# A change to a kernel

A Trainium2 kernel in raw Bass. Each change is traced through the code before it is run; then its result is given, and at the end why.

## The inputs

From the reference program:

~~~python
D_MODEL = 1024
BATCH = 1
SEQ = 512
DEPTH = 1
CHUNK = 64
Q_BLOCK = 128
DA_HEADS = 4
DA_HEAD_DIM = 64
DA_WIDTH = DA_HEADS * 2 * DA_HEAD_DIM
SB_HEADS = 8
SB_HEAD_DIM = 64
SB_WIDTH = SB_HEADS * SB_HEAD_DIM
MIX_WIDTH = DA_WIDTH + SB_WIDTH
IN_WIDTH = 3 * DA_WIDTH + 3 * SB_WIDTH
REL_BUCKETS = 32
REL_MAX_DIST = 128
N_GROUPS = 4
EXPERTS_PER_GROUP = 8
N_EXPERTS = N_GROUPS * EXPERTS_PER_GROUP
TOP_K = 2
EXPERT_HIDDEN = 512
MOE_BLOCK = 256
EPS = 1e-6
CTX_LEN = 256
GRID_W = 64
FOURIER_GROUPS = 4
FOURIER_GROUP_DIM = 128
FOURIER_WIDTH = FOURIER_GROUPS * FOURIER_GROUP_DIM
MLA_HEADS = 8
QK_NOPE_DIM = 64
QK_ROPE_DIM = 32
V_HEAD_DIM = 64
Q_LORA_RANK = 256
KV_LORA_RANK = 128
MIX_WIDTH_2 = FOURIER_WIDTH + MLA_HEADS * V_HEAD_DIM
KV_COL = FOURIER_WIDTH + Q_LORA_RANK
IN_WIDTH_2 = FOURIER_WIDTH + Q_LORA_RANK + KV_LORA_RANK + QK_ROPE_DIM
D_FF = -(-8 * D_MODEL // (3 * 256)) * 256
ROPE_BASE = 10000.0
NORM_EPS = 1e-6
_drawn_inputs = setup_inputs
def setup_inputs(seed=0):
    out = dict(first_inputs(seed))
    for name, value in second_inputs(seed + 1).items():
        if name != "x":
            out[name + "_2"] = value
    return out
def setup_inputs(seed=0):
    import zlib
    import numpy as np
    out = dict(_drawn_inputs(seed))
    spreads = {}
    factors = {'qn_g': 2.677,
     'kn_g': 3.153,
     'lam_q1': 62.068,
     'sb_out_g': 2.824,
     'b_router_g': 53.608,
     'b_router_e': 6.544,
     'ctx_2': 3.155,
     'g_q_a_2': 8.0,
     'g_kv_a_2': 2.978,
     'lam_k2': 2.77,
     'subln_g': 4.071,
     'g_ffn': 2.86,
     'b_ada_2': 3.83,
     'g_post_mix_2': 4.877,
     'g_pre_ffn_2': 3.261,
     'g_post_ffn_2': 4.54}
    for name, (base, spread) in spreads.items():
        noise = np.random.default_rng([zlib.crc32(name.encode()), seed]).standard_normal(out[name].shape)
        drawn = base * np.exp(spread * noise) if base else spread * noise
        out[name] = __import__('jax').numpy.asarray(drawn.astype(out[name].dtype))
    for name, factor in factors.items():
        out[name] = (out[name] * factor).astype(out[name].dtype)
    return out
~~~

## The kernel

This version passes the check below. Parts that the changes do not touch are left out, as marked.

~~~python
from contextlib import ExitStack
import numpy as np
import concourse.bass as bass
from concourse import mybir
F32 = mybir.dt.float32
F32R = mybir.dt.float32r
SBUF_BYTES = 229376
I32 = mybir.dt.int32
ALU = mybir.AluOpType
ACT = mybir.ActivationFunctionType
AX = mybir.AxisListType.X
EPS = 1e-6
NSLOT = 5
SLOT = 4096
CAP = 64
NE = 32
NOVF = 15
NTILE = NE + NOVF
NEG = -1e30
LN_EXP = 6
N_PARAM = 927
EARLY = 3
C_ID, C_BLK, C_ONE, C_NTRI, C_NONE, C_STRI, C_REV, C_IOTA, C_IE, C_THR, C_PERM, C_I99, C_THH, C_FOLD, C_END = (
    0, 128, 256, 384, 512, 640, 768, 896, 1024, 1056, 1064, 1192, 1200, 1208, 1272)
def flat(x):
    for y in x:
        if y is None:
            continue
        if isinstance(y, list):
            yield from flat(y)
        else:
            yield y
class Queue:
    def __init__(self, sem):
        self.sem, self.n, self.items = sem, 0, []
    def op(self, fn, *after):
        self.n += 1
        self.items.append((fn, list(flat(after)), self.sem, 1))
        return (self.sem, self.n)
    def dma(self, line, fn, *after):
        line.n += 16
        self.items.append((fn, list(flat(after)), line.sem, 16))
        return (line.sem, line.n)
    def raw(self, fn):
        self.items.append((fn, None, None, 0))
    def run(self, eng):
        seen = {}
        for fn, after, sem, by in self.items:
            if after is None:
                fn(eng)
                continue
            for s, v in after:
                if seen.get(s, 0) < v:
                    eng.wait_ge(s, v)
                    seen[s] = v
            fn(eng).then_inc(sem, by)
class Line:
    def __init__(self, sem):
        self.sem, self.n = sem, 0
def program(nc, I, out):
    ctx = ExitStack()
    with ctx:
        body(nc, ctx, I, out)
def body(nc, ctx, I, out):
    base, end = {}, [-(-(SBUF_BYTES - nc.sbuf_bytes_remaining) // 32) * 32]
    def sb(name, shape, dt=F32):
        base[name] = end[0]
        end[0] += -(-4 * int(np.prod(shape[1:])) // 32) * 32
        assert end[0] <= SBUF_BYTES
        return nc.alloc_sbuf_tensor_at(name, shape, dt, offset=base[name])
    def again(name, shape, on, at=0):
        return nc.alloc_sbuf_tensor_at(name, shape, F32R, offset=base[on] + 4 * at)
    def sem(name):
        return ctx.enter_context(nc.semaphore(name))
    nline = [0]
    def line():
        nline[0] += 1
        return Line(sem(f"d{nline[0]}"))
    def DUMP(name, ap, *after):
        if DBG is None:
            return
        d = nc.dram_tensor("dbg_" + name, tuple(ap.shape), F32, kind="ExternalOutput").ap()
        l_ = line()
        DBG.append(name)
        G.dma(l_, lambda e: e.dma_start(d, ap), *after)
    PE, V, A, G, SP = (Queue(sem(n)) for n in ("pe", "dve", "act", "pool", "sp"))
    ring = sb("ring", [128, NSLOT, SLOT])
    X = sb("X", [128, 4, 1024])
    B1 = sb("B1", [128, 4096])
    B23 = sb("B23", [128, 12288])
    B2, B3 = B23[:, 0:4096], B23[:, 4096:12288]
    TO = sb("TO", [128, 4096])
    TMP = sb("TMP", [128, 4096])
    CST = sb("CST", [128, C_END])
    PRM = sb("PRM", [128, N_PARAM + 320])
    LW = sb("LW", [128, 512])
    SMI = sb("SMI", [128, 12], I32)
    ps = ctx.enter_context(nc.psum_tensor("ps", [128, 8, 512], F32))
    psf = ps[:, :, :].rearrange("p b n -> p (b n)")
    P = [ps[:, b, :] for b in range(8)]
    free = [None] * 8
    ydram = nc.dram_tensor("yslots", (NTILE * CAP, 1024), F32, kind="Internal").ap()
    bdram = nc.dram_tensor("biasrow", (4, 640), F32, kind="Internal").ap()
# ... lines 104 to 117 left out
    def prm(n):
        at[0] += n
        assert at[0] <= N_PARAM + 320
        return PRM[:, at[0] - n:at[0]]
# ... lines 122 to 128 left out
    WR = prm(512).rearrange("p (c n) -> p c n", c=8)
    RB = prm(4)[0:32, :]
    assert at[0] == N_PARAM
    MOD = prm(96).rearrange("p (k r) -> p k r", r=2)
# ... lines 133 to 141 left out
    S = prm(8).rearrange("p (j t) -> p j t", j=2)
# ... lines 143 to 146 left out
    items, arrive, released, where, before = [], [], {}, [], []
    def kview(w, c0, c1):
        return w[:, c0:c1].rearrange("(c p) n -> p c n", p=128)
    def item(*parts):
        items.append(parts)
# ... lines 152 to 165 left out
    def slot_at(i, lo, hi):
        k = where[i]
        return ring[:, k, lo:hi] if k < NSLOT else (B3[:, 0:4096], B3[:, 4096:8192], TO)[k - NSLOT][:, lo:hi]
    def slot(i, n, cols, at=0):
        return slot_at(i, at, at + n * cols).rearrange("p (c n) -> p c n", c=n)
    def issue(i, after):
        ln = slotline[where[i]]
        for off, n, cols, src in items[i]:
            dst = slot(i, n, cols, off)
            t = SP.dma(ln, lambda e, dst=dst, src=src: e.dma_start(dst, src), after)
        arrive.append(t)
    def release(i, tok):
        released[i] = tok
        more()
    held, later_than = set(), []
    def more():
        while len(arrive) < len(items):
            i = len(arrive)
            j = before[i] if before[i] is not None else -where[i]
            if j not in released or i in held:
                return
            issue(i, [released[j], later_than])
# ... lines 188 to 190 left out
    I_ADA = len(items)
    for b in range(12):
        item((0, 8, 512, kview(I["w_ada_2"][0], 512 * b, 512 * b + 512)))
    I_WO = len(items)
    for h in range(2):
        item((0, 8, 512, kview(I["w_o"][0], 512 * h, 512 * h + 512)))
    I_EXP = len(items)
# ... lines 198 to 206 left out
    I_OUT = len(items)
    for h in range(2):
        item((0, 8, 512, kview(I["w_out_2"][0], 512 * h, 512 * h + 512)))
    I_GU = len(items)
# ... lines 211 to 213 left out
    I_DN = len(items)
# ... lines 215 to 228 left out
    OHB = TMP[0:32, 3072:3712]
    tbias = A.dma(lb, lambda e: e.dma_start(OHB, I["OHB"]))
    def ln_exp_table():
        A.raw(lambda e: e.add_instruction(mybir.InstLoadActFuncSet(
            name=nc.get_next_instruction_name(), engine=e.engine, act_func_set_id=LN_EXP, ins=[], outs=[])))
    def rstd(dst, src, n, *after):
        t = A.op(lambda e: e.activation(dst, src, ACT.Ln, scale=1.0 / n, bias=epsc[0:src.shape[0], :]), *after, teps)
        return A.op(lambda e: e.activation(dst, dst, ACT.Exp, scale=-0.5), t)
    teps = V.op(lambda e: e.memset(epsc, EPS))
    ln_exp_table()
    def transposes(b, pieces, *after):
        def go(e):
            for o, s in pieces:
                last = e.transpose(o, s, ident[0:s.shape[0], 0:s.shape[0]])
            return last
        return PE.op(go, *after)
    def mms(seq, *after):
        def go(e):
            for o, l, r, st, sp in seq:
                last = e.matmul(o, l, r, start=st, stop=sp, skip_group_check=True)
            return last
        return PE.op(go, *after)
    def acc(o, pairs):
        n = len(pairs)
        return [(o, l, r, k == 0, k == n - 1) for k, (l, r) in enumerate(pairs)]
    def halves(high, low, src, *after):
        th = A.op(lambda e: e.activation(high, src, ACT.Copy), *after)
        return V.op(lambda e: e.tensor_tensor(low, src, high, ALU.subtract), th)
    def scaled_halves(high, low, src, scale, *after):
        th = A.op(lambda e: e.activation(high, src, ACT.Identity, scale=scale), *after)
        return V.op(lambda e: e.scalar_tensor_tensor(out=low, in0=src, scalar=scale, in1=high, op0=ALU.mult, op1=ALU.subtract), th)
    def three(o, lh, ll, rh, rl, first, last):
        return [(o, lh, rh, first, False), (o, lh, rl, False, False), (o, ll, rh, False, last)]
    nb = [0]
    def bank():
        nb[0] = (nb[0] + 1) % 8
        return nb[0]
    def row_stats(src, junk, after):
        res = []
        for t in range(len(after)):
            u = A.op(lambda e, t=t: e.activation(junk, src[:, t, :], ACT.Square, accum_out=ss[:, t:t + 1]), after[t], res[-1:])
            res.append(rstd(rs[:, t:t + 1], ss[:, t:t + 1], 1024, u))
        return res
    def rows_to_cols(src, dst, after, scale, bias=None):
# ... lines 273 to 287 left out
    def scale_rows(dst, src, t, *after):
        return [A.op(lambda e, k=k: e.activation(dst[:, k, :], src[:, k, :], ACT.Identity, scale=rs[:, k:k + 1]), t[k], *after) if k % 2 else
                V.op(lambda e, k=k: e.tensor_scalar(dst[:, k, :], src[:, k, :], rs[:, k:k + 1], None, ALU.mult), t[k], *after)
                for k in range(4)]
    def by_chunk(seq, chunks, *after):
        n = len(seq) // len(chunks)
        for c, tok in enumerate(chunks):
            t = mms(seq[n * c:n * c + n], tok, *after)
        return t
# ... lines 297 to 301 left out
    TBR = [TMP[:, a:a + 512] for a in (0, 512, 3072, 3584)]
# ... lines 303 to 308 left out
    free[b0], free[b1] = t0, t1
# ... lines 310 to 315 left out
    HH, HL = (again(n, [128, 8, 512], o) for n, o in (("HH", "B23"), ("HL", "TO")))
# ... lines 317 to 320 left out
    QX = ring[:, 4, :].rearrange("p (s m n) -> p s m n", s=2, m=4)
    dq1, sq1 = QX[:, 0], QX[:, 1]
    tz = [G.op(lambda e, z=z: e.memset(z, 0.0)) for z in (dq[64:128], dq1[0:64], sq[64:128], sq1[0:64])]
    hold, hold_n = {}, [0]
    def col_norm(dst, src, b, n, ind, gain, after, gready, tmp=TMP[:, 1024:3072], nb=None):
        k = hold_n[0] = 1 - hold_n[0]
        w = src.shape[1]
        sqr, den = ((TO[:, 0:512], LW[:, 0:512]) if tmp is None else
                    (tmp[:, 1024 * k + 512 * j:1024 * k + 512 * j + w] for j in range(2)))
        t = A.op(lambda e: e.activation(sqr, src, ACT.Square), after, hold.get(k))
        b2 = bank() if nb is None else nb
        t = mms([(P[b2][:, 0:w], ind, sqr, True, True)], t, free[b2])
        t = A.op(lambda e: e.activation(den, P[b2][:, 0:w], ACT.Ln, scale=1.0 / n, bias=epsc), t, hold.get(k), teps)
        free[b2] = t
        t = A.op(lambda e: e.activation(den, den, ACT.Exp, scale=-0.5), t)
        dsts = dst if isinstance(dst, list) else [dst]
        w_ = 128 // len(dsts)
        for j, d in enumerate(dsts):
            r = slice(w_ * j, w_ * j + w_)
            t = V.op(lambda e, d=d, r=r: e.scalar_tensor_tensor(out=d[r], in0=src[r], scalar=gain[r], in1=den[r], op0=ALU.mult,
                                                                op1=ALU.mult), t, gready)
        hold[k] = t
        if b is not None:
            free[b] = t
        return t
    UH, UL = ([again(f"{n}{k}", [128, 1024], "ring", SLOT * 3 + 2048 * k + a) for k in range(2)] for n, a in (("UH", 0), ("UL", 1024)))
    free_u = [None, None]
    def split_u(bufs, n, src, *after):
        hi, lo = (w[n % 2][:, :].rearrange("p (c n) -> p c n", c=src.shape[1]) for w in bufs)
        return hi, lo, halves(hi, lo, src, free_u[n % 2], *after)
    def cols_done(name, m, b, t):
        if name == "sk":
            free[b] = V.op(lambda e: e.tensor_copy(sk[:, m, :], P[b]), t, tbr)
        elif name == "sq":
            for j, d in enumerate((sq, sq1)):
                r = slice(64 * j, 64 * j + 64)
                u = A.op(lambda e, d=d, r=r: e.activation(d[r, m, :], P[b][r, :], ACT.Copy, scale=0.125), t)
            free[b] = u
        else:
            col_norm([dq[:, m, :], dq1[:, m, :]] if name == "dq" else dk[:, m, :], P[b], b, 64, blk,
                     qg if name == "dq" else kg, t, tqg)
        ready[name].append(free[b])
    def proj_unit(n):
        name, u = names[n // 4], n % 4
        w = slot(n // 4, 8, 512)
        res = split_u((UH, UL), n, w[:, :, 128 * u:128 * u + 128] if name[1] != "v" else w[:, 2 * u:2 * u + 2, :], arrive[n // 4])
        if u == 3:
            release(n // 4, res[2])
        return res
    names = ["dq", "dk", "dv", "sq", "sk", "sv"]
    ready.update({name: [] for name in names})
    ready["dq"] += tz
    ready["sq"] += tz
    thT = []
    for c in range(8):
        if c == 2:
            ahead = proj_unit(0)
        b = bank()
        t = transposes(b, [(P[b][:, 128 * k:128 * k + 128], xn[:, k, 128 * c:128 * c + 128]) for k in range(4)], tx, free[b], tcst)
        free[b] = scaled_halves(HH[:, c, :], HL[:, c, :], P[b], g_attn[:, c:c + 1], t, tprm)
        thT.append(free[b])
    CS = LW[:, 0:256].rearrange("p (k r) -> p k r", r=32)
    ce = small[:, 0:16].rearrange("p (k r) -> p k r", r=2)
    t = A.op(lambda e: e.activation(ce, cc, ACT.Exp, scale=-1.0), tprm)
    t = V.op(lambda e: e.tensor_scalar(ce, ce, 1.0, None, ALU.add), t)
    t = V.op(lambda e: e.reciprocal(ce, ce), t)
    t1 = V.op(lambda e: e.memset(CS, 0.0))
    tCS = V.op(lambda e: e.tensor_tensor(CS[:, :, 0:2], cc, ce, ALU.mult), t, t1)
    AD = [B1[:, 2048 + 512 * g:2560 + 512 * g] for g in range(3)] + [B2[:, 2048 + 512 * g:2560 + 512 * g] for g in range(3)]
    free_ad, tm, adb, adt = [None] * 6, [], {}, {}
    def ada_buffer(b):
        return b if b < EARLY else 3 + b % 3
    def ada(b, on, *after):
        w = slot(I_ADA + b, 8, 512)
        t = mms([(P[on][32 * (c % 4):32 * (c % 4) + 32, :], CS[:, c, :], w[:, c, :], c < 4, c >= 4) for c in range(8)],
                tCS, arrive[I_ADA + b], free[on])
        release(I_ADA + b, t)
        k = ada_buffer(b)
        free[on] = free_ad[k] = V.op(lambda e: e.tensor_copy(AD[k], P[on]), t, free_ad[k], *after)
    def ada_cols(b, on):
        k = ada_buffer(b)
        t = transposes(on, [(P[on][:, 128 * j:128 * j + 128], AD[k][:, 128 * j:128 * j + 128]) for j in range(4)], free_ad[k], free[on])
        free_ad[k] = t
        v = P[on].rearrange("p (j g r) -> p j r g", j=4, g=4)[:, :, 0:2, :]
        m = MOD[:, 4 * b:4 * b + 4, :]
        free[on] = V.op(lambda e: e.tensor_reduce(m, v, AX, ALU.add), t)
        tm.append(V.op(lambda e: e.tensor_tensor(m, m, bada[:, 4 * b:4 * b + 4].unsqueeze(2).to_broadcast([128, 4, 2]), ALU.add),
                       free[on], tprm))
    later = None
    lz = line()
    early = {18: 0, 21: 1, 22: 2}
    for n in range(24):
        name, u = names[n // 4], n % 4
        if 4 <= n < 4 + NOVF:
            tzero = A.dma(lz, lambda e, n=n: e.dma_start(
                ydram[CAP * (NE + n - 4):CAP * (NE + n - 3), :].rearrange("p (m n) -> p m n", m=2), dq[64:128, 0:2, :]), tz)
        hi, lo, t = ahead
        if name[1] != "v":
            b = bank()
            t = by_chunk([x for c in range(8) for x in three(P[b], hi[:, c, :], lo[:, c, :], HH[:, c, :], HL[:, c, :], c == 0, c == 7)],
                         thT if n == 0 else [thT], t, free[b])
        else:
            if u == 0:
                vb = [bank() for _ in range(4)]
            t = mms([x for k in range(4) for c in range(2) for x in three(
                P[vb[k]], HH[:, 2 * u + c, 128 * k:128 * k + 128], HL[:, 2 * u + c, 128 * k:128 * k + 128], hi[:, c, :], lo[:, c, :],
                u == 0 and c == 0, u == 3 and c == 1)], thT, t, [free[b] for b in vb] if u == 0 else None)
        free_u[n % 2] = t
        if n - 1 in early:
            ada_cols(early[n - 1], bank())
        if n < 23:
            ahead = proj_unit(n + 1)
        if later:
            cols_done(*later)
        later = (name, u, b, t) if name[1] != "v" else None
        if n in early:
            ada(early[n], bank(), thT)
        if name[1] == "v" and u == 3:
            dst = dv if name == "dv" else sv
            for k, b in enumerate(vb):
                free[b] = A.op(lambda e, b=b, k=k, dst=dst: e.activation(dst[:, k, :], P[b], ACT.Copy), t, free_ad[0:3])
                ready[name].append(free[b])
    tproj = t
    TB = TO[:, 0:2048].rearrange("p (h n) -> p h n", h=4)
    OD = TO[:, 2048:4096].rearrange("p (t n) -> p t n", t=4)
    tTB = []
    for h in range(4):
        b = bank()
        t2 = mms([(P[b], rev, TBR[h], True, True)], tTBR, free[b], tcst)
        free[b] = V.op(lambda e, h=h, b=b: e.tensor_copy(TB[:, h, :], P[b]), t2)
        tTB.append(free[b])
    tTB.append(V.op(lambda e: e.memset(TB[0:64, :, 448:512], NEG), tTB))
    lj = LW[:, 256:320]
    tl = []
    for j in range(2):
        tl.append(V.op(lambda e, j=j: e.tensor_tensor_reduce(
            lj, lam[:, 128 * j:128 * j + 64], lam[:, 128 * j + 64:128 * j + 128], 1.0, 0.0,
            ALU.mult, ALU.add, lt[:, j:j + 1]), tprm, tl))
    t = A.op(lambda e: e.activation(lt[:, 2:4], lt[:, 0:2], ACT.Exp), tl)
    t = V.op(lambda e: e.tensor_tensor(nlam, lt[:, 3:4], lt[:, 2:3], ALU.subtract), t)
    tlam = V.op(lambda e: e.tensor_scalar(nlam, nlam, -0.2, None, ALU.add), t)
    tslg = V.op(lambda e: e.tensor_scalar(slg, slg, 0.8, None, ALU.mult), tprm)
    E = [[TMP[:, 1024 * k + 512 * j:1024 * k + 512 * j + 512] for j in range(2)] for k in range(3)]
    WT = [TMP[:, 3072 + 512 * k:3584 + 512 * k] for k in range(2)]
    free_e, free_wt = [None] * 3, [None, None]
    q_items = [(qt, h) for qt in (3, 2, 1, 0) for h in range(4)]
    negm, expd, wdone, odone = {}, {}, {}, []
    def da_scores(i):
        qt, h = q_items[i]
        W = 128 * qt + 128
        k, p = i % 3, 2 * (i % 2)
        t = mms([(P[p + j][:, 0:W], (dq, dq1)[j][:, h, 128 * qt:128 * qt + 128], dk[:, h, 0:W], True, True) for j in range(2)],
                ready["dq"], ready["dk"], free[p], free[p + 1])
        m2, n2 = mx[:, 2 * k:2 * k + 2], nm[:, 2 * k:2 * k + 2]
        tj = []
        for j in range(2):
            u = V.op(lambda e, j=j: e.tensor_tensor_reduce(
                E[k][j][:, 0:W], P[p + j][:, 0:W], TB[:, h, 512 - W:512], 1.0, -3e38, ALU.add, ALU.max, m2[:, j:j + 1]),
                t, tTB, free_e[k], tl)
            free[p + j] = u
            tj.append(u)
        u = V.op(lambda e: e.tensor_scalar(n2, m2, -1.0, None, ALU.mult), tj)
        negm[i] = u
    def da_exp(i):
        qt, h = q_items[i]
        W = 128 * qt + 128
        k = i % 3
        n2, z2 = nm[:, 2 * k:2 * k + 2], zz[:, 2 * k:2 * k + 2]
        expd[i] = [A.op(lambda e, j=j: e.activation(E[k][j][:, 0:W], E[k][j][:, 0:W], ACT.Exp, bias=n2[:, j:j + 1],
                                                    accum_out=z2[:, j:j + 1]), negm[i]) for j in range(2)]
    def da_norm(i):
        qt, h = q_items[i]
        W = 128 * qt + 128
        k = i % 3
        z2, r2 = zz[:, 2 * k:2 * k + 2], rz[:, 2 * k:2 * k + 2]
        u = V.op(lambda e: e.reciprocal(r2, z2), expd[i])
        u1 = V.op(lambda e: e.tensor_scalar(r2[:, 1:2], r2[:, 1:2], nlam, None, ALU.mult), u, tlam)
        u2 = V.op(lambda e: e.tensor_scalar(E[k][0][:, 0:W], E[k][0][:, 0:W], r2[:, 0:1], None, ALU.mult), u)
        wdone[i] = V.op(lambda e: e.scalar_tensor_tensor(out=E[k][0][:, 0:W], in0=E[k][1][:, 0:W], scalar=r2[:, 1:2],
                                                         in1=E[k][0][:, 0:W], op0=ALU.mult, op1=ALU.add), u1, u2)
    def da_turn(i):
        qt, h = q_items[i]
        W = 128 * qt + 128
        k, w = i % 3, i % 2
        t = transposes(4, [(P[4][:, 128 * c:128 * c + 128], E[k][0][:, 128 * c:128 * c + 128]) for c in range(qt + 1)],
                       wdone[i], free[4])
        free_e[k] = t
        free[4] = A.op(lambda e: e.activation(WT[w][:, 0:W], P[4][:, 0:W], ACT.Copy), t, free_wt[w])
    def da_out(i):
        qt, h = q_items[i]
        w, b = i % 2, 6 + qt % 2
        t = mms(acc(P[b][:, 128 * h:128 * h + 128],
                    [(WT[w][:, 128 * c:128 * c + 128], dv[:, c, 128 * h:128 * h + 128]) for c in range(qt + 1)]),
                free[4], free[b] if h == 0 else None, ready["dv"])
        free_wt[w] = t
        if h == 3:
            free[b] = A.op(lambda e: e.activation(OD[:, qt, :], P[b], ACT.Copy), t)
            odone.append(free[b])
    turns = list(range(9))
    for i in range(18):
        if i < 16:
            da_scores(i)
        if i >= 2:
            da_turn(i - 2)
        if i < 16:
            da_exp(i)
        if 1 <= i < 17:
            da_norm(i - 1)
        if i in turns:
            ada(EARLY + turns.index(i), 5, tTB)
        if i - 1 in turns:
            ada_cols(EARLY + turns.index(i - 1), 5)
        if i >= 2:
            da_out(i - 2)
    t = V.op(lambda e: e.tensor_scalar(Am, MOD[:, 8:16, :], 1.0, None, ALU.add), tm)
    tmod = [V.op(lambda e: e.tensor_tensor(Am, Am, g_pre.unsqueeze(2).to_broadcast([128, 8, 2]), ALU.mult), t)]
    t = V.op(lambda e: e.tensor_scalar(Af, MOD[:, 32:40, 0], 1.0, None, ALU.add), tm)
    tmod.append(V.op(lambda e: e.tensor_tensor(Af, Af, g_pref, ALU.mult), t))
    tmod.append(V.op(lambda e: e.tensor_tensor(GPm, MOD[:, 16:24, 0], g_post, ALU.mult), tm))
    tmod.append(V.op(lambda e: e.tensor_tensor(GPf, MOD[:, 40:48, 0], g_postf, ALU.mult), tm))
    oT = B2.rearrange("p (c n) -> p c n", c=8)
    LP = [TMP[:, 1280 * k:1280 * k + 1280] for k in range(2)]
    AE = [TMP[:, 2560:3840], B2[:, 0:1280], ring[:, 3, 2560:3840]]
    LH = [again("LH0", [128, 1280], "ring", SLOT * 3), again("LH1", [128, 1280], "B1")]
    LL = [again("LL0", [128, 1280], "ring", SLOT * 3 + 1280), again("LL1", [128, 1280], "TO", 512)]
    TRI = again("TRI", [128, 256], "ring", SLOT * 3 + 3840)
    ntr, nor = TRI[:, 0:128], TRI[:, 128:256]
    off = [0, 512, 896, 1152]
    grp = [(0, 512), (512, 896), (896, 1280)]
    after_da = [odone, tmod, wdone[15], free_e, free_wt, tproj]
    free_lp, free_ae, free_lh = [after_da] * 2, [after_da] * 3, [after_da] * 2
    ttri = V.op(lambda e: e.tensor_copy(TRI[:, :], CST[:, C_NTRI:C_NTRI + 256]), after_da)
    odv = TO[:, 2048:4096].rearrange("p (g n) -> p g n", n=128)
    jk = LW[:, 256:384]
    tss, tod = [tmod], []
    def od_norm(i):
        for g in range(4 * i, 4 * i + 4) if i < 4 else ():
            tss.append(V.op(lambda e, g=g: e.tensor_tensor_reduce(
                jk, odv[:, g, :], odv[:, g, :], 1.0, 0.0, ALU.mult, ALU.add, sso[:, g:g + 1]), odone, tss[-1:]))
        if i == 4:
            tss.append(rstd(rso, sso, 128, tss))
        elif i > 4:
            o = odv[:, 8 * (i - 5):8 * (i - 5) + 8, :]
            r = rso[:, 8 * (i - 5):8 * (i - 5) + 8].unsqueeze(2).to_broadcast([128, 8, 128])
            tod.append(V.op(lambda e: e.tensor_tensor(o, o, r, ALU.mult), tss))
    sbout = []
    zdone, ldone, sdone, adone = {}, {}, {}, {}
    def place(i, c):
        b = 3 * (i % 2) + min(c, 2)
        lo = 256 if c == 3 else 0
        return P[b][:, lo:lo + 512 - 128 * c]
    blocks = [[0], [1], [2, 3]]
    def select(d, t):
        return G.op(lambda e: e.affine_select(out=d, in_=d, compare_op=ALU.is_gt, fill=0.0, base=0,
                                              pattern=[[1, 128]], channel_multiplier=-1), t)
    def sb_z(i):
        m = i // 2
        for g in (2, 1, 0):
            zdone[i, g] = mms([(place(i, c), sk[:, m, 128 * c:128 * c + 128], (sq, sq1)[i % 2][:, m, 128 * c:512], c < 3, True)
                               for c in blocks[g]], ready["sq"], ready["sk"], free[3 * (i % 2) + g])
    def sb_log(i, g):
        k, (lo, hi) = i % 2, grp[g]
        src, d = P[3 * k + g][:, 0:hi - lo], LP[k][:, lo:hi]
        u = A.op(lambda e: e.activation(d, src, ACT.Abs), zdone[i, g], free_lp[k], after_da)
        u = A.op(lambda e: e.activation(d, d, ACT.Exp, scale=-1.0), u)
        u = A.op(lambda e: e.activation(d, d, ACT.Ln, bias=1.0), u)
        u = V.op(lambda e: e.scalar_tensor_tensor(out=d, in0=src, scalar=0.0, in1=d, op0=ALU.max, op1=ALU.add), u)
        us = [select(LP[k][:, off[c]:off[c] + 128], u) for c in blocks[g]]
        h, l = LH[k][:, lo:hi], LL[k][:, lo:hi]
        t = V.op(lambda e: e.tensor_copy(h, d), us, free_lh[k])
        ldone[i, g] = V.op(lambda e: e.tensor_tensor(l, d, h, ALU.subtract), t)
    def sb_sum(i):
        k = i % 2
        def add(o, tri, tri_r, d):
            n = 512 - 128 * d
            if n >= 256:
                return [(o, tri_r, x[k][:, off[d]:off[d] + n], False, True) for x in (LH, LL)]
            return [(o, tri, LP[k][:, off[d]:off[d] + n], False, True)]
        for g in (2, 1, 0):
            seq = []
            for c in blocks[g]:
                o = place(i, c)
                seq += add(o, ntri, ntr, c)
                for d in range(c + 1, 4):
                    seq += add(o[:, 128 * (d - c):512 - 128 * c], none, nor, d)
            sdone[i, g] = mms(seq, ldone[i, g], ttri)
        free_lp[k] = free_lh[k] = sdone[i, 0]
    def sb_exp(i, g):
        b, a, (lo, hi) = 3 * (i % 2) + g, i % 3, grp[g]
        d = AE[a][:, lo:hi]
        free[b] = A.op(lambda e: e.activation(d, P[b][:, 0:hi - lo], ACT.Exp), sdone[i, g], free_ae[a])
        adone.setdefault(i, []).extend([free[b]] + [select(AE[a][:, off[c]:off[c] + 128], free[b]) for c in blocks[g]])
    def sb_o(m):
        b = 6 + m % 2
        heads = (2 * m, 2 * m + 1)
        t = mms([(P[b][64 * j:64 * j + 64, 128 * c:512], sv[:, c, 64 * i:64 * i + 64], AE[i % 3][:, off[c]:off[c] + 512 - 128 * c],
                  c == 0, c == 3) for c in range(4) for j, i in enumerate(heads)], [adone[i] for i in heads], ready["sv"], free[b])
        for i in heads:
            free_ae[i % 3] = t
        free[b] = V.op(lambda e: e.tensor_copy(oT[:, 4 + m, :], P[b]), t)
        sbout.append(free[b])
    def sb_norm(m):
        hold.update({0: list(sb_hold), 1: list(sb_hold)})
        sbn.append(col_norm(oT[:, 4 + m, :], oT[:, 4 + m, :], None, 64, blk, sbg, sbout[m], tprm, None, 6 + m % 2))
        sb_hold.append(sbn[-1])
    toT = [None] * 8
    OH_, OL_ = (again(n, [128, 8, 512], "B23", 4096 + 4096 * k) for k, n in enumerate(("OH", "OL")))
    VH, VL = ([again(f"{n}{k}", [128, 1024], "B1", 2048 * k + a) for k in range(2)] for n, a in (("VH", 0), ("VL", 1024)))
    def wo_unit(n):
        h, u = n // 4, n % 4
        res = split_u((VH, VL), n, slot(I_WO + h, 8, 512)[:, 2 * u:2 * u + 2, :], arrive[I_WO + h])
        if u == 3:
            release(I_WO + h, res[2])
        return res
    def turn_od(m, b):
        t = transposes(b, [(P[b][:, 128 * k:128 * k + 128], OD[:, k, 128 * m:128 * m + 128]) for k in range(4)], tod, free[b])
        free[b] = scaled_halves(OH_[:, m, :], OL_[:, m, :], P[b], slg, t, tslg, tsb)
        toT[m] = free[b]
# ... lines 639 to 670 left out
    for n in range(8):
        h, u = n // 4, n % 4
        hi, lo, t = ahead
        if u == 0:
            vb = [4 * h + k for k in (2, 3, 0, 1)] if h else list(range(4))
        if n == 2:
            sb_norm(3)
# ... lines 678 to 698 left out
    D = TMP[:, 0:3584]
    release(-NSLOT - 1, [two, tx1])
    dat = [0]
    def tmp(*shape):
        n = int(np.prod(shape))
        v = D[:, dat[0]:dat[0] + n]
        dat[0] += n
        if len(shape) == 2:
            return v.rearrange("p (a b) -> p a b", a=shape[0])
        if len(shape) == 3:
            return v.rearrange("p (a b c) -> p a b c", a=shape[0], b=shape[1])
        return v
    def v(fn, *after):
        return V.op(fn, (V.sem, V.n), *after)
    def tt(o, a, b, op, *after):
        return v(lambda e: e.tensor_tensor(o, a, b, op), *after)
    def ts(o, a, s1, s2, op0, op1=None, *after):
        if op1 is None:
            return v(lambda e: e.tensor_scalar(o, a, s1, None, op0), *after)
        return v(lambda e: e.tensor_scalar(o, a, s1, s2, op0, op1), *after)
    def red(o, a, op):
        return v(lambda e: e.tensor_reduce(o, a, AX, op))
    def bc(a, n):
        return a.unsqueeze(len(a.shape)).to_broadcast(list(a.shape) + [n])
    def mid(a, n):
        return a.unsqueeze(1).to_broadcast([a.shape[0], n, a.shape[1]])
    b = bank()
    LT = TMP[:, 3584:4096]
# ... lines 727 to 732 left out
    L = tmp(4, 36)
# ... lines 734 to 736 left out
    free[b] = tt(L2, pl[:, :, 64:100], bc(rs, 36), ALU.mult)
# ... lines 738 to 740 left out
    def first_max(l, n, m):
        top, eq, oh = tmp(4), tmp(4, n), tmp(4, n)
        red(top, l, ALU.max)
        tt(eq, l, bc(top, n), ALU.is_equal)
        tt(eq, eq, mid(i99[:, 0:n], 4), ALU.mult)
        ix = tmp(4)
        red(ix, eq, ALU.min)
        tt(oh, mid(i99[:, 0:n], 4), bc(ix, n), ALU.is_equal)
        return top, oh
# ... lines 750 to 758 left out
    MM = tmp(2, 4, 32)
    for j, oh in enumerate((oh1, oh2)):
        tt(MM[:, j].rearrange("p t (g n) -> p t g n", g=4), oh.unsqueeze(2).to_broadcast([128, 4, 4, 8]), bc(goh, 8), ALU.mult)
    MS = tmp(4, 32)
# ... lines 763 to 777 left out
    def each(a):
        return a.unsqueeze(1).unsqueeze(1).to_broadcast([128, 2, 4, 32])
# ... lines 780 to 789 left out
    free[br] = v(lambda e: e.tensor_copy(cnt, P[br][:, 128:160]))
# ... lines 791 to 813 left out
    SI = SMI[:, 0:8].rearrange("p (j t) -> p j t", j=2)
# ... lines 815 to 818 left out
    OH = [B2[:, 512 * k:512 * k + 512].rearrange("p (t n) -> p t n", t=4) for k in range(2)]
    OHX = B2[:, 1024:1536].rearrange("p (t n) -> p t n", t=4)
    XT = [B2[:, 1536 + 1024 * k:2560 + 1024 * k].rearrange("p (c n) -> p c n", c=8) for k in range(2)]
    SL = TMP[0:64, 0:512]
    HG = [TMP[0:64, 512 + 512 * k:1024 + 512 * k] for k in range(2)]
    HT = [TMP[:, 1536 + 256 * k:1792 + 256 * k].rearrange("p (f n) -> p f n", f=4) for k in range(2)]
    YS = [TMP[:, 2048 + 512 * k:2560 + 512 * k] for k in range(2)]
# ... lines 826 to 830 left out
    def onehots(p):
        k = p % 2
        u = []
        for j, dst in ((0, OH[k]), (1, OHX)):
            u.append(V.op(lambda e, j=j, dst=dst: e.scalar_tensor_tensor(
                out=dst, in0=bc(S[:, j, :], 128), scalar=-128.0 * p, in1=mid(iota, 4), op0=ALU.add, op1=ALU.is_equal),
                start, free_oh[k], (V.sem, V.n)))
        return V.op(lambda e: e.tensor_tensor(OH[k], OH[k], OHX, ALU.add), u)
# ... lines 839 to 870 left out
        free[b] = V.op(lambda e: e.tensor_tensor(HG[k], P[b][0:64, :], SL, ALU.mult), u, free_hg[k])
        hgt[e_] = free[b]
    def turn(e_):
        k = e_ % 2
        t = transposes(4, [(P[4][:, 64 * f:64 * f + 64], HG[k][:, 128 * f:128 * f + 128]) for f in range(4)], hgt[e_], free[4])
        free_hg[k] = [t, hgt[e_]]
        free[4] = V.op(lambda e: e.tensor_copy(HT[k], P[4][:, 0:256].rearrange("p (f n) -> p f n", f=4)), t, free_ht[k])
# ... lines 878 to 889 left out
        free[b] = A.op(lambda e: e.activation(YS[k], P[b], ACT.Copy), t, free_ys[k], start)
# ... lines 891 to 896 left out
    def context():
        ln_exp_table()
        st, rt, u = sso[:, 0:2], rso[:, 0:2], [tcx, start]
        for k in range(2):
            u.append(A.op(lambda e, k=k: e.activation(TMP[:, 3072:4096], crows[:, k, :], ACT.Square, accum_out=st[:, k:k + 1]), u))
        t = rstd(rt, st, 1024, u)
        t = [V.op(lambda e, k=k: e.tensor_scalar(crows[:, k, :], crows[:, k, :], rt[:, k:k + 1], None, ALU.mult), t) for k in range(2)]
        tcs.extend(t)
    def context_cols(c):
        u = transposes(5, [(P[5][:, 256 * d + 128 * k:256 * d + 128 * k + 128], crows[:, k, 128 * (c + d):128 * (c + d) + 128])
                           for d in range(2) for k in range(2)], tcs, free[5])
        for d in range(2):
            free[5] = V.op(lambda e, d=d: e.tensor_scalar(
                hcT[:, c + d, :], P[5][:, 256 * d:256 * d + 256], Am[:, c + d, 1:2], MOD[:, c + d, 1:2], ALU.mult, ALU.add), u, tmod)
        thc.append(free[5])
# ... lines 912 to 935 left out
    WQ = slot(iw, 2, 768)
    WKV = slot_at(iw, 1536, 2560)
    WF = slot(iw, 4, 128, 2560)
    QB = [ring[0:96, 3, 512 * h:512 * h + 512] for h in range(8)]
    KB = [ring[0:96, 4, 768 * h:768 * h + 768] for h in range(5)] + [TO[0:96, 1024 + 768 * h:1792 + 768 * h] for h in range(3)]
    KR = KB[0][64:96, :]
# ... lines 942 to 944 left out
    def turned_keys(b, src):
        return [(P[b][32 * (c % 4):32 * (c % 4) + 32, 0:src.shape[2]], W1[:, c, 384:416], src[:, c, :], c < 4, c >= 4)
                for c in range(8)]
    def keys(m, lo, hi, src, *after):
        b = bank()
        t = mms([(P[b][:, 0:hi - lo], WKV[:, 128 * m:128 * m + 128], src, True, True)], *after, free[b])
        fr = []
        for j in range(2):
            d, sr = KB[2 * m + j][0:64, lo:hi], P[b][64 * j:64 * j + 64, 0:hi - lo]
            fr.append(A.op(lambda e, d=d, sr=sr: e.activation(d, sr, ACT.Copy), t) if j else V.op(lambda e, d=d, sr=sr: e.tensor_copy(d, sr), t))
        free[b] = fr
        tK.extend(fr)
# ... lines 957 to 961 left out
    free[bx1] = u = V.op(lambda e, bx1=bx1: e.tensor_copy(kraw_c, P[bx1][:, 0:256]), t1)
# ... lines 963 to 969 left out
    free[bx1] = tkr[0]
# ... lines 971 to 976 left out
    OX = [TMP[:, 256 * j:256 * j + 256].rearrange("p (t n) -> p t n", t=4) for j in range(2)]
    XX = TMP[:, 512:1024].rearrange("p (c n) -> p c n", c=8)
    SX, HX, YX = TMP[0:64, 1024:1536], TMP[0:64, 1536:2048], TMP[:, 2304:2816]
    TX = TMP[:, 2048:2304].rearrange("p (f n) -> p f n", f=4)
# ... lines 981 to 984 left out
    def passes(step):
        def go(e):
            n = e.alloc_register("passes")
            e.reg_load(n, SMI[0:1, 8:9])
            with e.If_ne(n, 0):
                with e.Fori(0, e.snap(n, min_val=1, max_val=NOVF)):
                    step(e)
        return go
# ... lines 993 to 1011 left out
        def step(ins):
            n[0] += 1
            ins.then_inc(lVc, 1)
            e.wait_ge(lVc, n[0])
# ... lines 1016 to 1059 left out
    def act_pass(e):
        e.wait_ge(goA, 1)
        e.sem_clear(goA)
        e.wait_ge(lP, 2)
        e.activation(SX, P[2][64:128, :], ACT.Silu).then_inc(lA, 1)
        e.wait_ge(lP, 4)
        e.activation(YX, P[6], ACT.Copy).then_inc(lA, 1)
# ... lines 1067 to 1071 left out
    GB = [B3[:, 1024 * k:1024 * k + 1024] for k in range(8)]
# ... lines 1073 to 1077 left out
    DR = [B2[:, 128 * k:128 * k + 128] for k in range(4)]
    thT = [[] for _ in range(8)]
    def turned_rows(k, banks, t):
        for c in range(8):
            b = banks[c // 4]
            o, d = P[b][:, 128 * (c % 4):128 * (c % 4) + 128], hT[:, c, 128 * k:128 * k + 128]
            sca, bia = Am[:, c, 0:1], MOD[:, c, 0:1]
            if c >= 4:
                u = A.op(lambda e, o=o, d=d, sca=sca, bia=bia: e.activation(d, o, ACT.Identity, scale=sca, bias=bia), t[c // 4])
            else:
                u = V.op(lambda e, o=o, d=d, sca=sca, bia=bia: e.tensor_scalar(d, o, sca, bia, ALU.mult, ALU.add), t[c // 4])
            thT[c].append(u)
            free[b] = u
    later = []
# ... lines 1092 to 1115 left out
    FT, FC = B3[:, 0:4096].rearrange("p (t n) -> p t n", t=4), B3[:, 4096:4352]
    Vv = B3[:, 4352:7424].rearrange("p (t n) -> p t n", t=6)
    KV = B3[:, 7424:7936]
# ... lines 1119 to 1130 left out
    for m in range(2):
        b = bank()
        bq.append(b)
        t = by_chunk(acc(P[b], [(W1[:, c, 128 * m:128 * m + 128], hT[:, c, :]) for c in range(8)]), [thT] if m else thT,
                     arrive[i1], free[b])
        u.append(A.op(lambda e, m=m, b=b: e.activation((sq0, sq1)[m], P[b], ACT.Square), t, thT))
    bl1, bl0 = bank(), bank()
    latent = acc(P[bl0], [(W1[:, c, 256:384], hT[:, c, :]) for c in range(8)])
    mms(latent[:4], thT, free[bl0])
    b = bank()
    t = mms([(P[b], ones, sq0, True, False), (P[b], ones, sq1, False, True)], u, free[b])
# ... lines 1142 to 1145 left out
        free[bq[m]] = V.op(lambda e, m=m: e.scalar_tensor_tensor(
            out=qa[:, m, :], in0=P[bq[m]], scalar=qag[:, m:m + 1], in1=den, op0=ALU.mult, op1=ALU.mult), t, tctx, tprm)
# ... lines 1148 to 1151 left out
    RT = LW[:, 0:512]
    wv = WKV[:, 512:1024]
    tV, tQ = [], []
    def queries(m, *on):
        b = bank()
        t = mms(acc(P[b], [(WQ[:, c, 128 * m:128 * m + 128], qa[:, c, :]) for c in range(2)]), tqa, arrive[iw], free[b])
        done = []
        for j, q in enumerate(on):
            d, sr = QB[2 * m + j][0:64, :], P[b][64 * j:64 * j + 64, :]
            done.append(V.op(lambda e, d=d, sr=sr: e.tensor_copy(d, sr), t) if q is V else
                        A.op(lambda e, d=d, sr=sr: e.activation(d, sr, ACT.Copy), t))
        free[b] = done
        tQ.extend(done)
    def positions(g):
        b = bank()
        t = mms(acc(P[b], [(WQ[:, c, 512 + 128 * g:640 + 128 * g], qa[:, c, :]) for c in range(2)]), tqa, arrive[iw], free[b])
        t = A.op(lambda e: e.activation(xr, P[b], ACT.Copy), t, tQ)
        u = V.op(lambda e: e.tensor_tensor(ur, P[b], RC, ALU.mult), t, tQ, tro)
        free[b] = [t, u]
        return t, u
    def turned(g, t, u):
        b = bank()
        t = mms([(P[b], perm, xr, True, True)], t, free[b])
        free[b] = V.op(lambda e: e.tensor_tensor(RT, P[b], RSn, ALU.mult), t, tQ, tkr)
        for h in range(4):
            r = slice(32 * h, 32 * h + 32)
            tQ.append(V.op(lambda e, h=4 * g + h, r=r: e.tensor_tensor(QB[h][64:96, :], ur[r], RT[r], ALU.add), u, free[b]))
    def values(k):
        b = bank()
        src = KVc[:, 128 * k:128 * k + 128] if k < 2 else KV[:, 128 * k - 256:128 * k - 128]
        t = mms([(P[b], src, wv, True, True)], tkvc if k < 2 else tkv, arrive[iw], free[b])
        free[b] = A.op(lambda e: e.activation(Vv[:, k, :], P[b], ACT.Copy), t, txo)
        tV.append(free[b])
# ... lines 1185 to 1212 left out
    DG = [B2[:, 2048 + 512 * n:2560 + 512 * n] for n in range(4)]
# ... lines 1214 to 1216 left out
    def spread(n):
        b = bank()
        t = mms([(P[b], ones, DG[n], True, True)], tdg[n], free[b])
        d = (gpm, gpf)[n // 2][:, 512 * (n % 2):512 * (n % 2) + 512]
        free[b] = V.op(lambda e: e.tensor_copy(d, P[b]), t, tQ, tK, tqa)
        tsp.append(free[b])
# ... lines 1223 to 1225 left out
    UT = [TMP[:, 0:512], TMP[:, 2048:2560]]
    AG, FS = TMP[:, 512:1536].rearrange("p (t n) -> p t n", t=4), TMP[:, 1536:2048]
    tut, free_ut, free_ag = {}, [ffree, ffree], [ffree]
    def four_in(g):
        b = bank()
        t = mms(acc(P[b], [(W0[:, c, 128 * g:128 * g + 128], hT[:, c, :]) for c in range(8)]), thT, arrive[i0], free[b])
        tut[g] = free[b] = A.op(lambda e: e.activation(UT[g % 2], P[b], ACT.Copy), t, free_ut[g % 2])
        return t
    def four_out(g, t):
        b = bank()
        t = mms([(P[b], WF[:, g, :], FS, True, True)], t, arrive[iw], free[b])
        free[b] = V.op(lambda e: e.tensor_copy(catT[:, g, :], P[b]), t, thT)
        tcat.append(free[b])
        return t
# ... lines 1240 to 1262 left out
    PT = [B[:, 0:3072].rearrange("p (k n) -> p k n", k=6) for B in (B1, B3)]
# ... lines 1264 to 1267 left out
    def mla_s(i):
        h, qt = i // 4, i % 4
        k, p = i % 3, 2 * (i % 2)
        o = psf[:, 512 * p:512 * p + 768]
        t = mms([(P[p], QB[h][:, 128 * qt:128 * qt + 128], KB[h][:, 0:512], True, True),
                 (P[p + 1][:, 0:256], QB[h][:, 128 * qt:128 * qt + 128], KB[h][:, 512:768], True, True)],
                tQ, tK, tkr, free[p], free[p + 1])
        m1, n1 = mx[:, k:k + 1], nm[:, k:k + 1]
        u = V.op(lambda e: e.tensor_reduce(m1, o, AX, ALU.max), t)
        u = V.op(lambda e: e.tensor_scalar(n1, m1, -sc, None, ALU.mult), u)
        nmax[i] = u
    def mla_e(i):
        k, p = i % 3, 2 * (i % 2)
        o, n1, z1 = psf[:, 512 * p:512 * p + 768], nm[:, k:k + 1], zz[:, k:k + 1]
        free[p] = free[p + 1] = A.op(lambda e: e.activation(E2[k], o, ACT.Exp, bias=n1, scale=sc, accum_out=z1),
                                     nmax[i], free_e[k], ffree)
    def mla_n(i):
        k = i % 3
        z1, r1 = zz[:, k:k + 1], rz[:, k:k + 1]
        u = V.op(lambda e: e.reciprocal(r1, z1), free[2 * (i % 2)])
        edone[i] = V.op(lambda e: e.tensor_scalar(E2[k], E2[k], r1, None, ALU.mult), u)
    def mla_t(i):
        h, qt, k = i // 4, i % 4, i % 3
        o = psf[:, 2048:2048 + 768]
        t = transposes(4, [(o[:, 128 * c:128 * c + 128], E2[k][:, 128 * c:128 * c + 128]) for c in range(6)],
                       edone[i], free[4], free[5])
        free_e[k] = t
        dst = PT[h % 2][:, :, 128 * qt:128 * qt + 128]
        free[4] = free[5] = A.op(lambda e: e.activation(dst, o.rearrange("p (c n) -> p c n", c=6), ACT.Copy), t, free_pt)
        tpt.append(free[4])
    def mla_o(m):
        b = 6 + m % 2
        t = mms([(P[b][64 * j:64 * j + 64, :], Vv[:, c, 64 * (2 * m + j):64 * (2 * m + j) + 64], PT[j][:, c, :], c == 0, c == 5)
                 for c in range(6) for j in range(2)], tpt, tV, free[b])
        free_pt[:] = [t]
        free[b] = V.op(lambda e: e.tensor_copy(catT[:, 4 + m, :], P[b]), t, thT)
        tcat.append(free[b])
    WO = [slot(I_OUT + h, 8, 512) for h in range(2)]
    for i in range(35):
# ... lines 1307 to 1317 left out
        if 1 <= i < 33:
            mla_n(i - 1)
    tatt = list(tcat)
    free_yt = []
    def gated(k, b, t, gp):
        y = psf[:, 512 * b:512 * b + 1024]
        u = A.op(lambda e: e.activation(junk, y, ACT.Square, accum_out=ss[:, k:k + 1]), t, tsp)
        u = rstd(rs[:, k:k + 1], ss[:, k:k + 1], 1024, u)
        yt = TMP[:, 1024:2048]
        u = V.op(lambda e: e.scalar_tensor_tensor(out=yt, in0=y, scalar=rs[:, k:k + 1], in1=gp, op0=ALU.mult, op1=ALU.mult), u, free_yt)
        free[b] = free[b + 1] = u
        free_yt[:] = [V.op(lambda e: e.tensor_tensor(X[:, k, :], X[:, k, :], yt, ALU.add), u)]
        return free_yt[0]
    tx3 = []
    XH, XL = (again(n, [128, 8, 512], "ring", SLOT * k) for n, k in (("XH", 3), ("XL", 4)))
    WH = [again(f"WH{k}", [128, 2048], o, 0) for k, o in enumerate(("B1", "TO"))]
    WL = [again(f"WL{k}", [128, 2048], o, 2048) for k, o in enumerate(("B1", "TO"))]
    free_w = [tatt, tx3]
    nw = [0]
    def split(src, n, *after):
        k = nw[0] % 2
        nw[0] += 1
        hi, lo = (w[k][:, :].rearrange("p (c n) -> p c n", c=n) for w in (WH, WL))
        return k, hi, lo, halves(hi, lo, src, free_w[k], *after)
    taT, used, xused = [], {}, []
    def split_up(f):
        i, m = I_GU + f // 2, f % 2
        res = split(slot(i, 16, 256)[:, :, 128 * m:128 * m + 128], 16, arrive[i])
        if m == 1:
            release(i, res[3])
        return res
    def split_down(g):
        i = I_DN + g // 2
        res = split(slot(i, 2, 1024, 2048 * (g % 2)), 2, arrive[i])
        if g % 2 == 1 or g == 10:
            release(i, res[3])
        return res
    def split_rows(f):
        x = f % 8
        return halves(XH[:, x, :], XL[:, x, :], aT[:, f, :], taT[f], xused[x])
# ... lines 1358 to 1368 left out
        txn.append(V.op(lambda e, k=k: e.tensor_scalar(xn3[:, k, :], X[:, k, :], rs[:, k:k + 1], None, ALU.mult), u))
# ... lines 1370 to 1373 left out
    HF = [TMP[:, 1024 + 512 * k:1536 + 512 * k] for k in range(4)]
    free_hf = [[tsp, tx3]] * 4
    thT = []
    full = None
    for c in range(9):
# ... lines 1379 to 1388 left out
        if c:
            free_hf[(c - 1) % 4] = halves(XH[:, c - 1, :], XL[:, c - 1, :], HF[(c - 1) % 4], now)
            thT.append(free_hf[(c - 1) % 4])
    aT = B23[:, 0:11264].rearrange("p (f n) -> p f n", f=22)
    SG = HF[2:]
    free_sg = [thT, thT]
    for f in range(22):
        k, wh, wl, t = ahead
        b, b2 = bank(), bank()
        for o, g, bb in ((P[b], 0, b), (P[b2], 8, b2)):
            seq = [x for c in range(8) for x in three(o, wh[:, g + c, :], wl[:, g + c, :], XH[:, c, :], XL[:, c, :], c == 0, c == 7)]
            t = by_chunk(seq, thT if f == 0 else [thT], t, free[bb])
            used[bb] = t
        free_w[k] = t
        ahead = split_up(f + 1) if f < 21 else split_down(0)
        free[b] = A.op(lambda e, b=b, f=f: e.activation(SG[f % 2], P[b], ACT.Silu), used[b], free_sg[f % 2], tsp)
        free[b2] = free_sg[f % 2] = V.op(lambda e, b2=b2, f=f: e.tensor_tensor(aT[:, f, :], P[b2], SG[f % 2], ALU.mult),
                                         used[b2], free[b], thT)
        taT.append(free[b2])
    fin = []
    xused += [(PE.sem, PE.n)] * 8
    ln_exp_table()
    rows = [split_rows(f) for f in range(4)]
    def down(f, k, w, q, after):
        x, (_, wh, wl, tw) = f % 8, w
        seq = [y for h in range(2) for y in three(
            P[2 * k + h], XH[:, x, 128 * k:128 * k + 128], XL[:, x, 128 * k:128 * k + 128],
            wh[:, q, 512 * h:512 * h + 512], wl[:, q, 512 * h:512 * h + 512], f == 0, f == 21)]
        return mms(seq, tw, rows[f], after)
    for g in range(9):
        w, ahead = ahead, split_down(g + 1)
        for q in range(2):
            f = 2 * g + q
            if f + 4 < 22:
                rows.append(split_rows(f + 4))
            for k in range(4):
                xused[f % 8] = down(f, k, w, q, [free[2 * k], free[2 * k + 1]] if f == 0 else None)
# ... lines 1426 to 1442 left out
DBG = None
def constants():
# ... lines 1445 to 1462 left out
    c[:, C_FOLD:C_FOLD + 32] = np.tile(np.eye(32), (4, 1))
    c[:, C_FOLD + 32:C_FOLD + 64] = np.tile(c[0:32, C_PERM:C_PERM + 32], (4, 1))
# ... lines 1465 to 1481 left out
    return {"CST": c, "OHB": ohb, "FC": fc, "FT": ft, "ROPE": np.tile(rope, (4, 1))}
_INS = ["x", "w_in", "w_o", "w1", "w3", "w2", "ctx_2", "w_ada_2", "w_in_2", "w_q_b_2", "w_kv_b_2", "w_fourier_2", "w_out_2",
        "w_gate_2", "w_up_2", "w_down_2"]
def packed(a):
    def cols(v):
        return v.reshape(-1, 128).T
    def twice(v):
        return np.concatenate([v.reshape(-1), v.reshape(-1)])[:, None]
    def every(*vs):
        v = np.concatenate([v.reshape(-1) for v in vs])
        return np.broadcast_to(v[None, :], (128, v.size))
# ... lines 1493 to 1503 left out
def parted(a, w):
    h = a.reshape(a.shape[0], a.shape[1], 8, -1)
    return np.ascontiguousarray(np.concatenate([h[..., :w].reshape(*a.shape[:2], -1), h[..., w:].reshape(*a.shape[:2], -1)], axis=2))
def kernel(**inputs):
# ... lines 1508 to 1516 left out
    for n, a in given.items():
        arrays[f"in_{n}"] = a
        I[n] = nc.dram_tensor(f"in_{n}", a.shape, mybir.dt.from_np(a.dtype), kind="ExternalInput").ap()
    out = nc.dram_tensor("out_0", (1, 512, 1024), F32, kind="ExternalOutput").ap()
# ... lines 1521 to 1524 left out
~~~

## The check

Each version is built for the chip and then run in the instruction-level simulator with its race detector on. The run must end, and the outputs must be finite and agree with the reference within bounds. A version can fail by a data race, a semaphore race, a deadlock, NaN or inf, wrong values, a read of memory that it has not written, or a refusal by the build. The simulator fills memory that was never written with NaN and refuses most reads of bytes that still belong to an earlier tile.

## Change 1, to the kernel above

~~~diff
--- before.py
+++ after.py
@@ -396,7 +396,9 @@
                 tCS, arrive[I_ADA + b], free[on])
         release(I_ADA + b, t)
         k = ada_buffer(b)
-        free[on] = free_ad[k] = V.op(lambda e: e.tensor_copy(AD[k], P[on]), t, free_ad[k], *after)
+        def rows():
+            free[on] = free_ad[k] = V.op(lambda e: e.tensor_copy(AD[k], P[on]), t, free_ad[k], *after)
+        return rows
     def ada_cols(b, on):
         k = ada_buffer(b)
         t = transposes(on, [(P[on][:, 128 * j:128 * j + 128], AD[k][:, 128 * j:128 * j + 128]) for j in range(4)], free_ad[k], free[on])
@@ -408,7 +410,7 @@
                        free[on], tprm))
     later = None
     lz = line()
-    early = {18: 0, 21: 1, 22: 2}
+    early = {18: 0, 22: 1, 23: 2}
     for n in range(24):
         name, u = names[n // 4], n % 4
         if 4 <= n < 4 + NOVF:
@@ -434,7 +436,7 @@
             cols_done(*later)
         later = (name, u, b, t) if name[1] != "v" else None
         if n in early:
-            ada(early[n], bank(), thT)
+            ada(early[n], bank(), thT)()
         if name[1] == "v" and u == 3:
             dst = dv if name == "dv" else sv
             for k, b in enumerate(vb):
@@ -516,7 +518,7 @@
         if h == 3:
             free[b] = A.op(lambda e: e.activation(OD[:, qt, :], P[b], ACT.Copy), t)
             odone.append(free[b])
-    turns = list(range(9))
+    turns = [0,1,2,3,4,5,6,7,9]
     for i in range(18):
         if i < 16:
             da_scores(i)
@@ -527,9 +529,11 @@
         if 1 <= i < 17:
             da_norm(i - 1)
         if i in turns:
-            ada(EARLY + turns.index(i), 5, tTB)
+            rows = ada(EARLY + turns.index(i), 5, tTB)
         if i - 1 in turns:
-            ada_cols(EARLY + turns.index(i - 1), 5)
+            ada_cols(EARLY + turns.index(i - 1), 4)
+        if i in turns:
+            rows()
         if i >= 2:
             da_out(i - 2)
     t = V.op(lambda e: e.tensor_scalar(Am, MOD[:, 8:16, :], 1.0, None, ALU.add), tm)
~~~

### Trace

1. The hunks in order.
 - `ada`: the DVE copy P[on] → AD[k] moves into a closure `rows`, which is returned. It touches `free[on]` and `free_ad[k]`.
 - `early`: {18:0, 21:1, 22:2} becomes {18:0, 22:1, 23:2}. It touches the banks from `bank()`, AD[1], AD[2] and MOD columns 4 to 11.
 - The call in the projection loop becomes `ada(early[n], bank(), thT)()`, so the copy is recorded at once.
 - `turns`: 0..8 becomes 0..7 and 9.
 - Attention loop: `ada` keeps bank 5 but its copy is recorded later, after `ada_cols`, which moves from bank 5 to bank 4.

2. The closure. `rows` assigns only list entries, so `on`, `k`, `t` and `after` are the values of its own `ada` call. The right side is evaluated before the assignment, so the copy waits on the matmul token `t` and on the old `free_ad[k]`. Each `rows` is called before the name is rebound: in the projection loop at once, in the attention loop in the same trip under the same `if i in turns`. No copy is lost.

3. Can the later copy leave bank 5 unguarded? In trip 0, `ada(3, 5, tTB)` waits on `free[5]`, then `rows()` sets `free[5]` to the copy. In trip 1, `ada(4, 5, ...)` waits on that copy before its matmul. `ada_cols` no longer uses bank 5, so nothing falls between them. Bank 5 is ordered.

4. Can `ada_cols(..., 4)` spoil `da_out`, which uses `free[4]` as the token for WT? Trip 5:
 - `da_turn(3)` transposes into bank 4, then ScalarE copies it to WT[1] and `free[4]` is that copy.
 - `ada_cols(7, 4)` passes `free[4]` to its transposes, so the PE waits for the ScalarE copy.
 - The DVE reduce waits on those transposes and becomes `free[4]`.
 - `da_out(3)` waits on the reduce, which comes after the transposes, which waited for the WT copy.

 The chain holds by semaphores, and the next `da_turn(4)` waits on the reduce before rewriting bank 4. In trip 1 there is no `da_turn` yet, and `free[4]` is the bank's last projection-era token. No conflict on bank 4.

5. The AD buffers in the attention loop. `ada_buffer` gives k = 3, 4, 5 in rotation for b = 3..11. Trip 1 records transposes of AD[3], waiting on the copy of trip 0, then the copy into AD[4]. In trip 3, b = 6 returns to k = 3 and its copy waits on `free_ad[3]`, the transposes recorded in trip 1. The write and the reads of each buffer are ordered.

6. The skipped trip 8. Trip 7 runs `ada(10)` and `ada_cols(9)`. Trip 8 has i - 1 = 7, so `ada_cols(10, 4)`. Trip 9 has `turns.index(9)` = 8, so `ada(11)`, and i - 1 = 8 is not in `turns`. Trip 10 has i - 1 = 9, so `ada_cols(11, 4)`. All of b = 3..11 get their columns.

7. Could a shifted release leave `arrive[I_ADA + b]` missing when the build reads it? The slot placement is left out. In the projection loop, b = 1 moves to trip 22 and b = 2 to trip 23, so at least as many releases precede them as before. At attention trip 0, b = 0, 1, 2 have all been released, as before, and the release order is the same. Block 11 is one trip later; no printed use of an item falls between. Every op still waits only on tokens already recorded, and each queue runs in recorded order, so these hunks close no waiting cycle.

8. The projection loop, last trips, for `early` = {18:0, 22:1, 23:2}. The columns come from `if n - 1 in early: ada_cols(early[n - 1], bank())`.
 - n = 18: `ada(0)`. n = 19: n - 1 = 18, `ada_cols(0)`.
 - n = 22: `ada(1)`. n = 23: n - 1 = 22, `ada_cols(1)`.
 - n = 23: `ada(2)`, matmul and copy into AD[2]. `ada_cols(2)` needs n = 24.

 The loop is `range(24)`, so it ends at 23. Before the change the last key was 22 and trip 23 still turned block 2.

9. Does another line turn block 2? After the loop come `tproj = t`, the TB tables and the lambda ops, with no lines left out up to the Am computation. The attention loop calls `ada_cols(EARLY + turns.index(i - 1), 4)` with `EARLY` = 3, so its least argument is 3. Its first trip has i - 1 = -1, which is not in `turns`. Block 2 is never transposed and reduced.

10. Which bytes does that leave? `m = MOD[:, 4 * b:4 * b + 4, :]` with b = 2 is MOD[:, 8:12, :]. `MOD = prm(96)` is taken just after `assert at[0] == N_PARAM`, so it lies beyond the 927 parameter columns. Its only printed writers are the reduce and the bias add in `ada_cols`, and the bias add too is per block. Nothing printed fills columns 8 to 11.

11. Who reads them first? `tensor_scalar(Am, MOD[:, 8:16, :], 1.0, None, ALU.add)` reads columns 8 to 15 right after the attention loop, waiting on `tm`. That list has the tokens of 11 blocks instead of 12, so the wait is met and nothing hangs. Half of that operand, chunks 0 to 3 of the scale, is memory that was never written and holds NaN in the simulator. Am goes on to scale `hT` in `turned_rows`, so NaN would also spread if the read were allowed.

12. The other side of the `early` shift: at n = 23 the `sv` copies wait on `free_ad[0:3]`. For AD[2] that token is now the DVE copy rather than transposes. An overwrite of AD[2] would still follow its write, and no read follows, so no race arises there. The sv banks are four taken at n = 20; the three `bank()` calls at 22, 23 and 23 take other banks of the eight.

13. Weighing. The bank 4 and bank 5 moves, the closure and the skipped trip hold. Block 2's missing `ada_cols` is certain on every schedule: the Am add reads MOD[:, 8:12, :] unwritten. The expected failure is that read of never-written memory, with NaN as its other face.

Verdict before the run: it reads memory that it has not written, or goes out of bounds (chance of passing: 3 in 100).

### Result

The version read memory that it had not written, or went out of bounds.

~~~text
RuntimeError: Attempt to read data for sbuf tensor PRM_56 (id: 13) accessed memory that's partially uninitialized
~~~

## Trying a fix

Steps 8 to 11 found it: tensor PRM_56 in the message is PRM, which holds the unwritten MOD[:, 8:12, :]. The repair must supply `ada_cols(2)` in trip 23, before the `sv` copies, whose `free_ad[0:3]` wait likely protects AD[2] bytes that they overwrite.

~~~diff
--- before.py
+++ after.py
@@ -438,4 +438,6 @@
         if n in early:
             ada(early[n], bank(), thT)()
+            if n == 23:
+                ada_cols(early[n], bank())
         if name[1] == "v" and u == 3:
             dst = dv if name == "dv" else sv
~~~

Block 2's reduce and bias add now fill MOD[:, 8:12, :], and their token enters `tm` before Am. `free_ad[2]` becomes the transpose token that the `sv` copies await. From trip 20 the loop takes four banks for `sv` and four more, eight distinct ones, the same total as before the change. The remaining risk is a second fault in the attention loop's bank 4 and 5 moves, which the early stop may have hidden; their waits look complete. Chance of passing: 90 in 100.

The patched version passed the check.

The run confirms that `ada_cols(2)` in trip 23 cures the fault: Am's operand is written, and the attention loop's bank moves pass with it; no hunk was run alone, and the patched version was not run on a chip. It keeps every hunk of the change. Given up is the one-trip gap between block 2's copy into AD[2] and its columns; the `sv` copies wait for its transposes again, as they did before the change. Their overlap with AD[2] is a guess at left-out lines.

## Why change 1 failed

The rule that decides is the check's stated refusal of a read of memory that the program has not written; the code shows the missing write. Before the change the last key of `early` was 22, so trip 23 turned block 2 and all 12 blocks wrote their MOD columns. A chip would be harmed: Am would scale chunks 0 to 3 of `hT` by stale bytes (not run).

The trace in hindsight. The trace's forecast was right. Steps 8 to 11 decided it. Recounted, `tm` holds 2 + 9 = 11 block tokens in the failing version, as step 11 says, and the `bank()` calls after the sv banks are three, as step 12 says; the patched version makes four, which with the sv banks are eight distinct ones.

Step 7's "the release order is the same" holds only among the `ada` blocks: `proj_unit(23)`, recorded in trip 22, now releases item 5 before block 1 is released, where block 1 came first before the change. `more` still issues items in index order, so this is not the fault. Step 7 also rests partly on the left-out slot placement.

Step 4's "the bank's last projection-era token" is a guess, because earlier bank counts are left out and the TB loop also draws four banks; the ordering argument does not need it.

The patched version keeps the delayed `rows()`, the bank 4 columns and the shifted `early` and `turns`, so its run supports steps 4 and 7 for the simulator.

To carry over. When a step is consumed one trip later through a test such as `n - 1 in early`, and a change moves its trip, check that the consuming trip still lies inside the loop range, and list which block every remaining caller covers.
